# A change to a kernel

A Trainium2 kernel in raw Bass. Each change is traced through the code before it is run; then its result is given, and at the end why.

## The inputs

From the reference program:

~~~python
D_MODEL = 1024
BATCH = 1
SEQ = 512
DEPTH = 2
CHUNK = 64
Q_BLOCK = 128
EPS = 1e-6
GDN_WIDTH = D_MODEL // 2
GDN_HEAD_DIM = 128
GDN_HEADS = GDN_WIDTH // GDN_HEAD_DIM
CONV_K = 4
FOX_WIDTH = D_MODEL - GDN_WIDTH
FOX_HEAD_DIM = 64
FOX_HEADS = FOX_WIDTH // FOX_HEAD_DIM
MEM_TOKENS = 256
MEM_HEADS = 4
MEM_HEAD_DIM = D_MODEL // MEM_HEADS
PEER_HEADS = 8
PEER_KEYS = 128
PEER_EXPERTS = PEER_KEYS * PEER_KEYS
PEER_QDIM = 256
PEER_HALF = PEER_QDIM // 2
PEER_TOPK = 16
PEER_TOKEN_BLOCK = 128
IN_COLS = 3 * GDN_WIDTH + GDN_WIDTH + 2 * GDN_HEADS + 3 * FOX_WIDTH + FOX_HEADS
kernel_name = "hybrid_gdn_fox_peer_trunk"
_drawn_inputs = setup_inputs
def setup_inputs(seed: int = 0) -> dict:
    key = jax.random.key(seed)
    ks = jax.random.split(key, 26)
    nrm = jax.random.normal
    D = D_MODEL
    def gain(k, n):
        return 1.0 + 0.02 * nrm(k, (DEPTH, n), jnp.float32)
    dt = jnp.exp(jax.random.uniform(ks[5], (DEPTH, GDN_HEADS), jnp.float32,
                                    minval=np.log(1e-3), maxval=np.log(1e-1)))
    return {
        "x": nrm(ks[0], (BATCH, SEQ, D), jnp.float32),
        "mem": nrm(ks[1], (BATCH, MEM_TOKENS, D), jnp.float32),
        "mix_norm": gain(ks[2], D),
        "w_in": nrm(ks[3], (DEPTH, D, IN_COLS), jnp.float32) * D ** -0.5,
        "conv_w": nrm(ks[4], (DEPTH, CONV_K, 1, 3 * GDN_WIDTH), jnp.float32) * CONV_K ** -0.5,
        "a_log": jnp.log(jax.random.uniform(ks[6], (DEPTH, GDN_HEADS), jnp.float32, minval=1.0, maxval=16.0)),
        "dt_bias": dt + jnp.log(-jnp.expm1(-dt)),
        "gdn_out_norm": gain(ks[7], GDN_HEAD_DIM),
        "fox_q_norm": gain(ks[8], FOX_HEAD_DIM),
        "fox_k_norm": gain(ks[9], FOX_HEAD_DIM),
        "fox_f_bias": 2.0 + 0.5 * nrm(ks[10], (DEPTH, FOX_HEADS), jnp.float32),
        "w_out": nrm(ks[11], (DEPTH, D, D), jnp.float32) * D ** -0.5,
        "xattn_norm": gain(ks[12], D),
        "mem_norm": gain(ks[13], D),
        "w_mq": nrm(ks[14], (DEPTH, D, D), jnp.float32) * D ** -0.5,
        "w_mkv": nrm(ks[15], (DEPTH, D, 2 * D), jnp.float32) * D ** -0.5,
        "mq_norm": gain(ks[16], MEM_HEAD_DIM),
        "mk_norm": gain(ks[17], MEM_HEAD_DIM),
        "w_mo": nrm(ks[18], (DEPTH, D, D), jnp.float32) * D ** -0.5,
        "ffn_norm": gain(ks[19], D),
        "w_pq": nrm(ks[20], (DEPTH, D, PEER_HEADS * PEER_QDIM), jnp.float32) * D ** -0.5,
        "sub_keys": nrm(ks[21], (DEPTH, 2, PEER_HEADS, PEER_KEYS, PEER_HALF), jnp.float32) * PEER_HALF ** -0.5,
        "expert_u": nrm(ks[22], (DEPTH, PEER_EXPERTS, D), jnp.float32) * D ** -0.5,
        "expert_v": nrm(ks[23], (DEPTH, PEER_EXPERTS, D), jnp.float32) * PEER_HEADS ** -0.5,
    }
def setup_inputs(seed=0):
    import zlib
    import numpy as np
    out = dict(_drawn_inputs(seed))
    spreads = {}
    factors = {'xattn_norm': 3.627, 'mem_norm': 3.042, 'mq_norm': 3.55, 'mk_norm': 3.547}
    for name, (base, spread) in spreads.items():
        noise = np.random.default_rng([zlib.crc32(name.encode()), seed]).standard_normal(out[name].shape)
        drawn = base * np.exp(spread * noise) if base else spread * noise
        out[name] = __import__('jax').numpy.asarray(drawn.astype(out[name].dtype))
    for name, factor in factors.items():
        out[name] = (out[name] * factor).astype(out[name].dtype)
    return out
~~~

## The kernel

This version passes the check below. Parts that the changes do not touch are left out, as marked.

~~~python
import concourse.bass as bass
import numpy as np
from concourse import mybir
from contextlib import ExitStack
P = 128
D = 1024
SEQ = 512
DEPTH = 2
NT = SEQ // P
DC = D // P
CH = 64
GH = 4
# ... lines 13 to 17 left out
PH = 8
TOPK = 16
CONV_K = 4
NEXP_HI = 128
EPS = 1e-6
N_PAIRS = 11
# ... lines 24 to 41 stand in the diff
_at = 0
for _name, _n in (("mix", DC), ("xattn", DC), ("mem", DC), ("ffn", DC), ("conv", 12 * CONV_K), ("gdn_out", 1),
# ... lines 44 to 51 left out
CC = {}
# ... lines 53 to 61 left out
    same = (a // CH) == (b // CH)
# ... lines 63 to 82 left out
    return c
def trunk_kernel(nc, x, mem, weights, params, consts, keys, expert_u, expert_v, out):
# ... lines 85 to 91 stand in the diff
    ctx = ExitStack()
    with ctx:
        def sb(name, shape, dt=f32):
            return ctx.enter_context(nc.sbuf_tensor(name, shape, dt))
        def sem(name):
            return ctx.enter_context(nc.semaphore(name))
        X = sb("X", [P, NT, D])
# ... lines 99 to 107 left out
        PS = ctx.enter_context(nc.psum_tensor("PS", [P, 8, 512], f32))
        ident = cst[:, CC["ident"]:CC["ident"] + P]
# ... lines 110 to 114 left out
        iota = cst[:, CC["iota"]:CC["iota"] + P]
# ... lines 116 to 128 left out
        def area(name, offset, *dims, dt=f32):
            n = int(np.prod(dims))
            assert offset + n <= ARENA, (name, offset, dims)
            return nc.alloc_sbuf_tensor_at(name, [P, *dims], dt, offset=base + 4 * offset)[:]
        def area_r(name, offset, *dims):
            return area(name, offset, *dims, dt=f32r)
        def along(v, n):
            a = v.shape[1]
            return v.rearrange("p (a o) -> p a o", o=1).to_broadcast([P, a, n])
        def over(v, n):
            b = v.shape[1]
            return v.rearrange("p (o b) -> p o b", o=1).to_broadcast([P, n, b])
# ... lines 141 to 199 left out
        mem_hi, mem_lo = area_r("mem_hi", 16384, DC, MEM), area_r("mem_lo", 2048, DC, MEM)
# ... lines 201 to 203 left out
        xtmp = area("xtmp", 12288, 8, 512)
        h_hi, h_lo = area_r("h_hi", 0, DC, SEQ), area_r("h_lo", 4096, DC, SEQ)
# ... lines 206 to 221 stand in the diff
        v_hi, v_lo = area_r("v_hi", 0, QUAD, D), area_r("v_lo", 4096, QUAD, D)
        g_hi, g_lo = area_r("g_hi", 8192, QUAD, NG * P), area_r("g_lo", 9728, QUAD, NG * P)
# ... lines 224 to 230 stand in the diff
        top = sb("top", [P, 16, TOPK])
        topi = sb("topi", [P, 16, TOPK], u32)
# ... lines 233 to 239 stand in the diff
        own_place, layer_rows = places[:, 0:1], places[:, 1:2]
        act_index = area("act_index", 24320, N_SLOTS, dt=u32)
        place_f = area("place_f", 24448, N_SLOTS)
        x_loaded, const_loaded, out_stored = [sem(f"x_loaded{t}") for t in range(NT)], sem("const_loaded"), sem("out_stored")
        par_loaded, mem_loaded, keys_loaded = sem("par_loaded"), sem("mem_loaded"), sem("keys_loaded")
        w_loaded = [sem("w_loaded0"), sem("w_loaded1")]
        w_free = [sem("w_free0"), sem("w_free1")]
        layer_left, cleared, layer_entered = sem("layer_left"), sem("cleared"), sem("layer_entered")
        local = []
        def lsem(name):
            s = sem(name)
            local.append(s)
            return s
        stage_done = lsem("stage_done")
# ... lines 254 to 274 left out
        crow_saved, crow_loaded = lsem("crow_saved"), lsem("crow_loaded")
        fqk_hi_ready = lsem("fqk_hi_ready")
# ... lines 277 to 294 stand in the diff
        uhi_ready, ulo_ready, vhi_ready, vlo_ready = lsem("uhi_ready"), lsem("ulo_ready"), lsem("vhi_ready"), lsem("vlo_ready")
        act_done, gelu_done, wt_ready, whi_ready, wlo_ready = (lsem("act_done"), lsem("gelu_done"), lsem("wt_ready"),
# ... lines 297 to 299 left out
        (S_NORM1, S_PROJ, S_KQ, S_INV, S_SCAN, S_ONORM, S_FOX, S_OUT1, S_NORM2, S_XPROJ, S_XNORM,
         S_XATT, S_OUT2, S_NORM3, S_PQ, S_PICK, S_PEER) = range(17)
        def stage_end(eng, l, k):
            eng.drain().then_inc(stage_done, 1)
            eng.wait_ge(stage_done, 4 * (k + 1))
        def layer_end(eng, l):
            eng.sem_inc(layer_left, 1)
# ... lines 307 to 311 left out
        def _(sp):
# ... lines 313 to 316 left out
            with nc.sync.Fori(0, DEPTH) as l:
                w_layer = weights[bass.ds(l, 1)].rearrange("l q s p n -> (l q) s p n")
                for p in range(MIX_GROUPS):
# ... lines 320 to 325 left out
                    else:
                        sp.dma_start(wring[:, s].rearrange("p c n -> p (c n)"), w_layer[(p - 1) // 2, (p - 1) % 2]).then_inc(w_loaded[s], 16)
                with nc.sync.Fori(MIX_GROUPS // 2, N_PAIRS) as q:
                    for s in range(2):
                        sp.wait_ge(w_free[s], l * N_PAIRS + q + 1)
                        sp.dma_start(wring[:, s].rearrange("p c n -> p (c n)"),
                                     w_layer[bass.ds(q, 1), s].rearrange("q p n -> (q p) n")).then_inc(w_loaded[s], 16)
                u_layer = expert_u[bass.ds(l, 1)].rearrange("l i p n -> (l i) p n")
                v_layer = expert_v[bass.ds(l, 1)].rearrange("l (i p) n -> p (l i) n", p=P)
# ... lines 335 to 360 stand in the diff
                def load_pair(g, ks):
                    for k in ks:
                        half, r = k // QUAD, k % QUAD
                        if r == 0:
                            sp.wait_ge(wt_ready, g * PAIR + (k + 4))
                            load_gated(g * 2 + half, half)
                        sp.wait_ge(vhi_ready, g * PAIR + (k + 1))
                        sp.wait_ge(vlo_ready, g * PAIR + (k + 1))
# ... lines 369 to 377 left out
        def _(pe):
            mm = nc.tensor.matmul
# ... lines 380 to 389 left out
            def parts_product(bank_ap, a_hi, a_lo, b_hi, b_lo, first, final):
                mm(bank_ap, a_hi, b_hi, start=first, stop=False)
                mm(bank_ap, a_hi, b_lo, start=False, stop=False)
                return mm(bank_ap, a_lo, b_hi, start=False, stop=final)
# ... lines 394 to 425 left out
            def row_sums(base, lhsTs, squares):
                for i, lhsT in enumerate(lhsTs):
                    pe.wait_ge(sq_ready, base + i + 1)
                    mm(PS[0:NROW, 0, :], lhsT, squares[:, (base + i) % 2, :], start=i == 0, stop=i == len(lhsTs) - 1).then_inc(ss_done, 1)
            def spread_rows(base, rs_count, heads_of, rows, n=SEQ):
                pe.wait_ge(rs_ready, rs_count)
                for i, lhsTs in enumerate(heads_of):
# ... lines 433 to 436 left out
                    for half, lhsT in enumerate(lhsTs):
                        last = mm(PS[half * part:(half + 1) * part, 2 + i % 4, 0:n], lhsT, rows[:, 0:n], start=True, stop=True)
# ... lines 439 to 446 stand in the diff
                stage_end(pe, l, S_NORM1)
                def small_product(c, m):
                    return parts_product(PS[0:16, 7, :], w_hi[:, c % WCHUNKS, 0:16], w_lo[:, c % WCHUNKS, 0:16],
# ... lines 450 to 470 left out
                def qk_row_sum(i):
# ... lines 472 to 474 left out
                    at = i if i < 8 else 8 + 2 * (i - 8)
# ... lines 476 to 760 left out
                for t in range(NT):
                    if t >= 2:
                        pe.wait_ge(sc_stored, t - 1)
                    for k in range(16):
                        last = mm(PS[:, 4 * (t % 2) + k // 4, (k % 4) * P:(k % 4 + 1) * P], qp[:, k, t * P:(t + 1) * P], keys_sb[:, k, :],
                                  start=True, stop=True)
# ... lines 767 to 807 stand in the diff
                    pe.wait_ge(vhi_ready, g * PAIR + (k + 1 + QUAD))
                    pe.wait_ge(whi_ready, g * PAIR + (k + 1))
                    pe.wait_ge(vlo_ready, g * PAIR + (k + 1 + QUAD))
                    pe.wait_ge(wlo_ready, g * PAIR + (k + 3))
                    for i in range(2 * NG):
                        t, half = i // 2, i % 2
                        ts, hs = slice(t * P, (t + 1) * P), slice(half * 512, (half + 1) * 512)
# ... lines 815 to 830 left out
        def _(act):
# ... lines 832 to 863 left out
            for t in range(NT):
                act.wait_ge(x_loaded[t], 16)
                squares(t, X[:, t:t + 1], 1)
# ... lines 867 to 876 stand in the diff
                    split_w(l, p // 2, p % 2, LATE)
                def split_early(p):
                    split_w(l, p // 2, p % 2, EARLY)
                def raw_store(p):
                    for i in range(4 * (p - 1), 4 * p):
                        act.wait_ge(proj_done, i + 1)
                        fn(raw[:, i, 3:RW], PS[:, i % 8, :], ACT.Copy).then_inc(raw_stored, 1)
# ... lines 884 to 967 left out
                for t in range(NT):
                    act.dma_start(gb[:, :, t * P:(t + 1) * P],
                                  grow_dram[t * GH:(t + 1) * GH, :].rearrange("(o h) n -> o h n", o=1).to_broadcast([P, GH, P])).then_inc(gb_loaded, 16)
                stage_end(act, l, S_PROJ)
                act.wait_ge(gb_loaded, 16 * NT)
                fn(glast[:, :, :], gb[:, :, CH - 1:SEQ:CH], ACT.Exp)
                for t in range(NT):
                    act.wait_ge(diff_ready, t + 1)
                    fn(tmp[:, 0, :], tmp[:, 0, :], ACT.Exp, bias=zero_col, scale=-1.0)
                    fn(tmp[:, 1, :], tmp[:, 1, :], ACT.Exp)
                    act.drain().then_inc(decay_ready, 1)
                for h in range(GH):
# ... lines 980 to 985 stand in the diff
                    if k >= 6:
                        act.wait_ge(inv_done, k - 1)
                    fn(tmp[:, 2 + k % 2, :], PS[:, k % 2, :], ACT.Copy).then_inc(p_stored, 1)
                stage_end(act, l, S_INV)
                def uw_store(t):
# ... lines 991 to 993 left out
                    fn(u_tok[:, t, 0:2 * P].rearrange("p (h n) -> p h n", n=P), pair[:, :, 1, :], ACT.Copy).then_inc(uw_by_act, 1)
                def state_half(n):
                    act.wait_ge(state_done[0], n)
                    fn(tmp[:, n, 0:2 * P], PS[:, 2 * ((n - 1) % 2), 0:2 * P], ACT.Copy).then_inc(state_by_act, 1)
# ... lines 998 to 1044 left out
                stage_end(act, l, S_FOX)
                split_first(l, PAIR_OUT, x_hi, yT)
# ... lines 1047 to 1052 stand in the diff
                rstd(NT, NT + MT).then_inc(rstd_ready, NT + MT)
                stage_end(act, l, S_NORM2)
                split_first(l, PAIR_MQ, x_hi, hT)
                for i in range(DC // 2):
                    fn(mem_hi[:, 2 * i:2 * i + 2, :], memT[:, 2 * i:2 * i + 2, :], ACT.Copy).then_inc(x_hi_ready, 1)
                group_banks = [range(4), range(4, 8), range(8, 12), range(12, 16), range(16, 18), range(18, 20)]
                for g, banks in enumerate(group_banks):
# ... lines 1060 to 1107 left out
                split_first(l, PAIR_PQ, h_hi, hT)
                for g in range(4):
                    split_w(l, PAIR_PQ + g // 2, g % 2, LATE)
                    if g < 3:
                        split_w(l, PAIR_PQ + (g + 1) // 2, (g + 1) % 2, EARLY)
# ... lines 1113 to 1188 stand in the diff
                        act.wait_ge(v_loaded[k % QUAD], g * 32 + 16 * (k // QUAD) + 16)
                        act.wait_ge(tile_used, g * PAIR + (k + 1))
                        fn(v_hi[:, k % QUAD, :], v_raw[:, k % QUAD, :], ACT.Copy).then_inc(vhi_ready, 1)
                    def split_gated(k):
                        act.wait_ge(wt_ready, g * PAIR + (k + 9))
                        act.wait_ge(tile_used, g * PAIR + (k + 1))
                        fn(g_hi[:, k % QUAD, :], wt_ring[:, k % 2, :], ACT.Copy).then_inc(whi_ready, 1)
# ... lines 1196 to 1203 left out
        def _(dve):
# ... lines 1205 to 1238 left out
            def split_x(x0, dst, src, hi, step=1):
                for i in range(DC // step):
                    cs = slice(i * step, (i + 1) * step)
                    dve.wait_ge(x_hi_ready, x0 + i + 1)
                    v.tensor_tensor(dst[:, cs, :], src[:, cs, :], hi[:, cs, :].bitcast(f32), ALU.subtract).then_inc(x_lo_ready, 1)
# ... lines 1244 to 1247 left out
            v.tensor_reduce(own_place, gate0[:], AX.X, ALU.add)
# ... lines 1249 to 1251 left out
            with nc.vector.Fori(0, DEPTH) as l:
                dve.wait_ge(par_loaded, l * 16 + 16)
# ... lines 1254 to 1259 stand in the diff
                def convolve(m):
                    dve.wait_ge(raw_stored, m + 9)
# ... lines 1262 to 1269 left out
                def make_selectors():
# ... lines 1271 to 1275 left out
                    for shift in (0, LOW_ROW):
                        at = NROW2 - 1 + shift
# ... lines 1278 to 1313 left out
                def square_low(i):
# ... lines 1315 to 1324 left out
                    v.tensor_tensor(sq_lo[:, i % 2, :], sq_f[:, i % 2, :], sq_hi[:, i % 2, :].bitcast(f32), ALU.subtract).then_inc(sq_ready, 1)
                def apply_qk(i, rs):
                    x_i = qk_items[i]
                    if i < 8:
                        v.tensor_tensor(x_i, x_i, rs, ALU.mult).then_inc(normed, 1)
# ... lines 1330 to 1335 stand in the diff
                for m in range(4):
                    convolve(m)
# ... lines 1338 to 1517 left out
                add_residual(8)
                stage_end(dve, l, S_OUT2)
# ... lines 1520 to 1525 stand in the diff
                    dve.drain()
                    v.match_replace(scratch, best_v[:, 0:8], values, NEG)
                    v.max_index(best_i[:, 0:8], best_v[:, 0:8], values)
                    dve.drain()
# ... lines 1530 to 1538 stand in the diff
                        v.tensor_tensor(cand.rearrange("p (a b) -> p a b", b=TOPK), along(top[:, 2 * h, :], TOPK),
# ... lines 1540 to 1591 stand in the diff
                v.tensor_scalar(place_f[:], place_f[:], layer_rows, float(SEQ), ALU.subtract, ALU.mult)
                dve.drain()
                v.tensor_scalar(act_index[:], place_f[:], own_place, None, ALU.add)
                dve.drain().then_inc(index_ready, 1)
                with v.Fori(0, NEXP_HI // PAIR) as g:
                    def gated_acts(k):
                        half, r = k // QUAD, k % QUAD
                        if r == 0:
                            dve.wait_ge(gate_loaded[half], g * 16 + 16)
# ... lines 1601 to 1612 stand in the diff
                    def low_values(k):
                        dve.wait_ge(vhi_ready, g * PAIR + (k + 1 + QUAD))
                        v.tensor_tensor(v_lo[:, k % QUAD, :], v_raw[:, k % QUAD, :], v_hi[:, k % QUAD, :].bitcast(f32), ALU.subtract).then_inc(vlo_ready, 1)
                    def gathered_value(k):
                        r = k % GATHERS
                        dve.drain()
                        dve.wait_ge(row_gathered[r], l * (16 * N_SLOTS // GATHERS) + g * (16 * PAIR // GATHERS) + 16 * (k // GATHERS + 1))
                        v.scalar_tensor_tensor(X[:, 0, :], v_rows[r][:], w0[:, bass.ds(g * PAIR + k, 1)], X[:, 0, :],
                                               ALU.mult, ALU.add).then_inc(macs_done, 1)
                    def gathered_weights(half):
                        slots = bass.ds(g * PAIR + half * PAIR // 2, PAIR // 2)
                        dve.wait_ge(act_gathered[half], l * (16 * N_SLOTS // 2) + g * (16 * PAIR // 2) + 16 * PAIR // 2)
# ... lines 1625 to 1632 left out
                for i in range(2 * NG):
                    t, half = i // 2 + 1, i % 2
# ... lines 1635 to 1641 left out
        def _(pool):
            g = nc.gpsimd
            pool.wait_ge(const_loaded, 16)
            def split_w(q, s, cols=512):
                for c in range(DC):
                    pool.wait_ge(w_hi_ready, q * (2 * DC) + (s * DC + c + 1))
                    g.tensor_tensor(w_lo[:, c % WCHUNKS, 0:cols], wring[:, s, c, 0:cols], w_hi[:, c % WCHUNKS, 0:cols].bitcast(f32),
                                    ALU.subtract).then_inc(w_lo_ready, 1)
                pool.drain().then_inc(w_free[s], 1)
# ... lines 1651 to 1657 stand in the diff
                split_w(0, 1)
                with g.Fori(1, MIX_GROUPS // 2) as q:
# ... lines 1660 to 1678 left out
                for k in range(4 * LEVELS):
# ... lines 1680 to 1685 left out
                    g.tensor_tensor(tmp[:, k % 2, :].rearrange("p (h n) -> p h n", n=P),
                                    A[:, t, :].rearrange("p (h n) -> p h n", n=P), over(level(k // 4), GH), ALU.mult).then_inc(lev_ready, 1)
# ... lines 1688 to 1691 left out
                for k, pairs in ((S_OUT1, [PAIR_OUT]), (S_NORM2, []), (S_XPROJ, [PAIR_MQ, PAIR_MK, PAIR_MV]), (S_XNORM, []), (S_XATT, []),
                                 (S_OUT2, [PAIR_MO]), (S_NORM3, [])):
                    for q in pairs:
# ... lines 1695 to 1697 left out
                pool.dma_start(keys_sb.rearrange("p k n -> p (k n)"), keys[bass.ds(l, 1)].rearrange("l p n -> (l p) n")).then_inc(keys_loaded, 16)
# ... lines 1699 to 1713 stand in the diff
                        g.indirect_dma_start(act0[:, k:k + 1], None, acts_by_place,
                                             bass.IndirectOffsetOnAxis(act_index[:, k:k + 1], 0)).then_inc(act_gathered[half_group % 2], 16)
                def gather_row(k):
                    if k >= GATHERS:
                        pool.wait_ge(macs_done, k - GATHERS + 1)
                    g.indirect_dma_start(v_rows[k % GATHERS][:], None, value_rows,
                                         bass.IndirectOffsetOnAxis(row_index[:, k:k + 1], 0)).then_inc(row_gathered[k % GATHERS], 16)
                value_rows = expert_v.rearrange("l e d -> (l e) d")
                acts_by_place = acts_dram.rearrange("i p (n o) -> (i p n) o", o=1)
                for slot in range(2):
                    pool.wait_ge(act_saved[slot], 16 * NEXP_HI // 2)
# ... lines 1725 to 1778 left out
~~~

## The check

Each version is built for the chip and then run in the instruction-level simulator with its race detector on. The run must end, and the outputs must be finite and agree with the reference within bounds. A version can fail by a data race, a semaphore race, a deadlock, NaN or inf, wrong values, a read of memory that it has not written, or a refusal by the build. The simulator fills memory that was never written with NaN and refuses most reads of bytes that still belong to an earlier tile.

## Change 1, to the kernel above

~~~diff
--- before.py
+++ after.py
@@ -24,18 +24,15 @@
 PAIR_VS, PAIR_OUT, PAIR_MQ, PAIR_MK, PAIR_MV, PAIR_MO, PAIR_PQ = 3, 4, 5, 6, 7, 8, 9
 WCHUNKS = 4
 NEG = -1e30
-HOT = 4
-HOTS = P // HOT
-GATE_CHUNKS = 4
-U_SPREAD = 16
-U_PICK = 20
-U_FIRST = NEXP_HI - (NT - 1) * (U_PICK + U_SPREAD)
+U_RING = 4
+LOWS_TO_BEST, LOWS_OF_DENSE, LOWS_OF_GATHERED = 9, 30, 15
+PICK_ORDER = (1, 2, 3, 0)
+SCATTERS = 8
 NG = NT - 1
 GATHERS = 4
 MIX_GROUPS = 8
 N_QK = 16
 N_SLOTS = P
-HOTS_PER_U = HOTS // U_SPREAD
 QUAD = 4
 PAIR = 2 * QUAD
 PC = {}
@@ -85,7 +82,7 @@
     f32, u32 = mybir.dt.float32, mybir.dt.uint32
     ALU, ACT, AX = mybir.AluOpType, mybir.ActivationFunctionType, mybir.AxisListType
     f32r = mybir.dt.float32r
-    gates_dram = nc.dram_tensor("gates_dram", (NG - 1, P, NEXP_HI, P), f32, kind="Internal").ap()
+    gates_dram = nc.dram_tensor("gates_dram", (NG, P, NEXP_HI, P), f32, kind="Internal").ap()
     crow_dram = nc.dram_tensor("crow_dram", (NT * FH, P), f32, kind="Internal").ap()
     grow_dram = nc.dram_tensor("grow_dram", (NT * GH, P), f32, kind="Internal").ap()
     acts_dram = nc.dram_tensor("acts_dram", (NEXP_HI, P, SEQ), f32, kind="Internal").ap()
@@ -206,16 +203,22 @@
         qp = area("qp", 28744, 16, SEQ)
         keys_sb = area("keys_sb", 16384, 16, P)
         scores = area("scores", 18432, NT, 16 * P)
-        hot_own = area("hot", 8192, 2, 2, HOT * P)
-        def hot(t, s):
-            return hot_own[:, s] if s < 2 else scores[:, t, (s - 2) * 2 * HOT * P:(s - 1) * 2 * HOT * P].rearrange("p (k n) -> p k n", k=2)
-        u_raw = area("u_raw", 10240, 2, DC * P)
-        u_hi, u_lo = area_r("u_hi", 12288, 2, DC * P), area_r("u_lo", 14336, 2, DC * P)
+        u_raw_0, u_hi_0, u_lo_0 = area("u_raw", 10240, 2, DC * P), area_r("u_hi", 12288, 2, DC * P), area_r("u_lo", 14336, 2, DC * P)
+        u_raw_2, u_hi_2, u_lo_2 = area("u_raw2", 26624, 2, DC * P), area_r("u_hi2", 28672, 2, DC * P), area_r("u_lo2", 30720, 2, DC * P)
+        def ring_of(first, second, slot):
+            return first[:, slot] if slot < 2 else second[:, slot - 2]
+        def u_raw(slot):
+            return ring_of(u_raw_0, u_raw_2, slot)
+        def u_hi(slot):
+            return ring_of(u_hi_0, u_hi_2, slot)
+        def u_lo(slot):
+            return ring_of(u_lo_0, u_lo_2, slot)
         act_ring = area("act_ring", 16384, 2, SEQ)
         picked = area("picked", 17408, 3, P)
         digitf = area("digitf", 17792, 2, P)
         digits = area("digits", 18048, 2, P, dt=u32)
-        gstage = area("gstage", 26624, NEXP_HI, P)
+        gate_place, gate_value = area("gate_place", 32768, NG, P, dt=u32), area("gate_value", 33152, NG, P)
+        zeros = area("zeros", 32384, 2 * P)
         rest = area("rest", 43008, 4, P)
         cand = area("cand", 43520, 2 * P)
         cand2 = area("cand2", 43776, 2 * P)
@@ -224,7 +227,7 @@
         wt_ring = area("wt_ring", 11264, 2, NG * P)
         v_raw = area("v_raw", 18432, QUAD, D)
         saved_ring = [area("saved0", 22528, QUAD, NG * P), area("saved1", 12032, QUAD, NG * P)]
-        gate_ring = [area("gates0", 43008, NG - 1, QUAD * P), area("gates1", 13568, NG - 1, QUAD * P)]
+        gate_ring = [area("gates0", 43008, NG, QUAD * P), area("gates1", 33600, NG, QUAD * P)]
         v_rows = [area(f"v_row{r}", at, D) for r, at in enumerate((14592, 15616, 16640, 24576))]
         act0 = area("act0", 24064, N_SLOTS)
         w0 = area("w0", 24192, N_SLOTS)
@@ -233,7 +236,6 @@
         topf = sb("topf", [P, 16, TOPK])
         best = sb("best", [P, PH, TOPK])
         besti = sb("besti", [P, PH, TOPK], u32)
-        pickT = sb("pickT", [P, 3, P])
         gate0 = sb("gate0", [P, N_SLOTS])
         row_index = sb("row_index", [P, N_SLOTS], u32)
         places = sb("places", [P, 2])
@@ -277,18 +279,17 @@
         gemm_done = lsem("gemm_done")
         xg_done, xg_stored = lsem("xg_done"), lsem("xg_stored")
         sc_done, sc_stored = lsem("sc_done"), lsem("sc_stored")
-        gate_diff, gate_exp, picks_ready, pickT_done, pickT_stored = (lsem("gate_diff"), lsem("gate_exp"), lsem("picks_ready"),
-                                                                      lsem("pickT_done"), lsem("pickT_stored"))
+        gate_diff, gate_exp, picks_ready = lsem("gate_diff"), lsem("gate_exp"), lsem("picks_ready")
+        zeros_ready, gates_zeroed, scatter_room = lsem("zeros_ready"), lsem("gates_zeroed"), lsem("scatter_room")
         x_hi_ready, x_lo_ready = lsem("x_hi_ready"), lsem("x_lo_ready")
         w_hi_ready, w_lo_ready, w_used = lsem("w_hi_ready"), lsem("w_lo_ready"), lsem("w_used")
-        hot_ready, spread_done, spread_stored = lsem("hot_ready"), lsem("spread_done"), lsem("spread_stored")
+        gates_scattered = [sem("gates_scattered0"), sem("gates_scattered1")]
         bc_done = lsem("bc_done")
         index_ready, macs_done = lsem("index_ready"), lsem("macs_done")
         act_gathered = [sem("act_gathered0"), sem("act_gathered1")]
         row_gathered = [sem(f"row_gathered{r}") for r in range(GATHERS)]
-        gates_out = lsem("gates_out")
         act_saved = [lsem("act_saved0"), lsem("act_saved1")]
-        u_loaded = [lsem("u_loaded0"), lsem("u_loaded1")]
+        u_loaded = [lsem(f"u_loaded{r}") for r in range(U_RING)]
         v_loaded = [lsem(f"v_loaded{r}") for r in range(QUAD)]
         gate_loaded = [lsem("gate_loaded0"), lsem("gate_loaded1")]
         saved_loaded = [lsem("saved_loaded0"), lsem("saved_loaded1")]
@@ -335,26 +336,31 @@
                 def load_u(n, slot):
                     sp.wait_ge(uhi_ready, n + 1)
                     sp.wait_ge(ulo_ready, n + 1)
-                    sp.dma_start(u_raw[:, slot], u_layer[bass.ds(n, 1)].rearrange("i p n -> (i p) n")).then_inc(u_loaded[slot], 16)
+                    sp.dma_start(u_raw(slot), u_layer[bass.ds(n, 1)].rearrange("i p n -> (i p) n")).then_inc(u_loaded[slot], 16)
                 sp.wait_ge(stage_done, 4 * (S_NORM3 + 1))
                 sp.dma_start(par[:], params[DEPTH - 1]).then_inc(par_loaded, 16)
-                with nc.sync.Fori(0, NEXP_HI // 2) as j:
-                    for slot in range(2):
-                        load_u(j * 2 + slot, slot)
+                for slot in range(2):
+                    load_u(slot, slot)
+                sp.wait_ge(stage_done, 4 * (S_PQ + 1))
+                for slot in range(2, U_RING):
+                    load_u(slot, slot)
+                with nc.sync.Fori(1, NEXP_HI // U_RING) as j:
+                    for slot in range(U_RING):
+                        load_u(j * U_RING + slot, slot)
                 gates_by_row = gates_dram.rearrange("t p i c -> p t (i c)")
                 def load_gated(quad, half):
                     sp.dma_start(gate_ring[half], gates_by_row[:, :, bass.ds(quad * (QUAD * P), QUAD * P)]).then_inc(gate_loaded[half], 16)
                     sp.dma_start(saved_ring[half], acts_dram[bass.ds(quad * QUAD, QUAD), :, P:SEQ].rearrange("i p n -> p i n")).then_inc(saved_loaded[half], 16)
                 def load_v(n, r):
                     sp.dma_start(v_raw[:, r], v_layer[:, bass.ds(n, 1), :].rearrange("p o n -> p (o n)")).then_inc(v_loaded[r], 16)
-                sp.wait_ge(picks_ready, NG)
-                sp.wait_ge(spread_done, 4 + (NG - 1) * HOTS)
-                sp.wait_ge(gates_out, 16 * GATE_CHUNKS * (NG - 1))
+                sp.wait_ge(index_ready, 1)
+                for r in range(QUAD):
+                    load_v(r, r)
                 for slot in range(2):
                     sp.wait_ge(act_saved[slot], 16 * QUAD // 2)
+                for half in range(2):
+                    sp.wait_ge(gates_scattered[half], l * (8 * NG * P) + 8 * NG * P)
                 load_gated(0, 0)
-                for r in range(QUAD):
-                    load_v(r, r)
                 sp.wait_ge(stage_done, 4 * (S_PICK + 1))
                 for slot in range(2):
                     sp.wait_ge(act_saved[slot], 16 * NEXP_HI // 2)
@@ -439,8 +445,7 @@
                     last.then_inc(bc_done, 1)
             pe.wait_ge(const_loaded, 16)
             with nc.tensor.Fori(0, DEPTH) as l:
-                pe.sem_inc(act_done, 2)
-                pe.sem_inc(spread_done, 4)
+                pe.sem_inc(act_done, U_RING)
                 pe.sem_inc(w_used, WCHUNKS)
                 pe.sem_inc(tile_used, QUAD)
                 norm_transposes(0, NT)
@@ -767,41 +772,18 @@
                     last.then_inc(sc_done, 1)
                 pe.drain().then_inc(stage_done, 1)
                 def expert_acts(n, slot):
-                    pe.wait_ge(uhi_ready, n + 3)
-                    pe.wait_ge(ulo_ready, n + 3)
+                    pe.wait_ge(uhi_ready, n + (U_RING + 1))
+                    pe.wait_ge(ulo_ready, n + (U_RING + 1))
                     pe.wait_ge(gelu_done, n + 1)
                     for c in range(DC):
                         cs = slice(c * P, (c + 1) * P)
-                        last = parts_product(PS[:, slot, :], u_hi[:, slot, cs], u_lo[:, slot, cs], h_hi[:, c, :], h_lo[:, c, :],
+                        last = parts_product(PS[:, slot, :], u_hi(slot)[:, cs], u_lo(slot)[:, cs], h_hi[:, c, :], h_lo[:, c, :],
                                              c == 0, c == DC - 1)
                     last.then_inc(act_done, 1)
                 pe.wait_ge(sc_stored, NT - 1)
-                with nc.tensor.Fori(0, U_FIRST // 2) as j:
-                    for slot in range(2):
-                        expert_acts(j * 2 + slot, slot)
-                for t in range(NG):
-                    u0 = U_FIRST + t * (U_PICK + U_SPREAD)
-                    with nc.tensor.Fori(0, U_PICK // 2 - 1) as j:
-                        for slot in range(2):
-                            expert_acts(j * 2 + (u0 + slot), slot)
-                    expert_acts(u0 + U_PICK - 2, 0)
-                    pe.wait_ge(picks_ready, t + 1)
-                    for k in range(3):
-                        last = nc.tensor.transpose(PS[:, 4, k * P:(k + 1) * P], picked[:, k, :], ident)
-                    last.then_inc(pickT_done, 1)
-                    expert_acts(u0 + U_PICK - 1, 1)
-                    with nc.tensor.Fori(0, U_SPREAD // 2) as j:
-                        for slot in range(2):
-                            expert_acts(j * 2 + (u0 + U_PICK + slot), slot)
-                            for m in range(HOTS_PER_U):
-                                ring = slot * HOTS_PER_U + m
-                                step = j * (2 * HOTS_PER_U) + (t * HOTS + ring)
-                                pe.wait_ge(hot_ready, step + 1)
-                                pe.wait_ge(spread_stored, step + 1)
-                                for e in range(HOT):
-                                    es = slice(e * P, (e + 1) * P)
-                                    last = mm(PS[:, 5 + ring % 2, es], hot(t + 1, ring % 4)[:, 1, es], hot(t + 1, ring % 4)[:, 0, es], start=True, stop=True)
-                                last.then_inc(spread_done, 1)
+                with nc.tensor.Fori(0, NEXP_HI // U_RING) as j:
+                    for slot in range(U_RING):
+                        expert_acts(j * U_RING + slot, slot)
                 stage_end(pe, l, S_PICK)
                 def expert_values(g, k, first, final):
                     r = k % QUAD
@@ -867,10 +849,9 @@
             rstd(0, NT)
             with nc.scalar.Fori(0, DEPTH) as l:
                 act.sem_inc(raw_stored, 8)
-                act.sem_inc(gelu_done, 2)
-                act.sem_inc(uhi_ready, 2)
+                act.sem_inc(gelu_done, U_RING)
+                act.sem_inc(uhi_ready, U_RING)
                 act.sem_inc(vhi_ready, QUAD)
-                act.sem_inc(spread_stored, 2)
                 act.drain().then_inc(rstd_ready, NT)
                 stage_end(act, l, S_NORM1)
                 def split_late(p):
@@ -980,6 +961,10 @@
                     if h >= 2:
                         act.wait_ge(qd_ready, h - 1)
                     fn(tmp[:, 6 + h % 2, :], gb[:, h, :], ACT.Exp).then_inc(eg_ready, 1)
+                act.wait_ge(zeros_ready, 1)
+                for t in range(NG):
+                    act.dma_start(gates_dram[t].rearrange("p i c -> p (i c)").rearrange("p (r n) -> p r n", n=2 * P),
+                                  zeros.rearrange("p (o n) -> p o n", o=1).to_broadcast([P, NEXP_HI // 2, 2 * P])).then_inc(gates_zeroed, 16)
                 stage_end(act, l, S_KQ)
                 for k in range(4, 4 * LEVELS):
                     act.wait_ge(p_done, k - 3)
@@ -1047,6 +1032,7 @@
                 split_w(l, PAIR_OUT, 0, LATE)
                 split_w(l, PAIR_OUT, 1, range(DC))
                 stage_end(act, l, S_OUT1)
+                act.wait_ge(gates_zeroed, 16 * NG)
                 squares(NT, X, NT)
                 act.wait_ge(mem_loaded, l * 16 + 16)
                 squares(2 * NT, memx, MT)
@@ -1113,76 +1099,44 @@
                     for b in range(4 * g, 4 * g + 4):
                         act.wait_ge(xg_done, 20 + b + 1)
                         fn(qp[:, b, :], PS[:, b % 8, :], ACT.Copy).then_inc(xg_stored, 1)
-                def split_u(n, half_n, slot):
-                    act.wait_ge(u_loaded[slot], half_n * 16 + 16)
+                def split_u(n, round_n, slot):
+                    act.wait_ge(u_loaded[slot], round_n * 16 + 16)
                     act.wait_ge(act_done, n + 1)
-                    fn(u_hi[:, slot, :], u_raw[:, slot, :], ACT.Copy).then_inc(uhi_ready, 1)
-                def gelu(n, slot):
-                    act.wait_ge(act_done, n + 3)
-                    fn(act_ring[:, slot, :], PS[:, slot, :], ACT.Gelu_apprx_tanh).then_inc(gelu_done, 1)
+                    fn(u_hi(slot), u_raw(slot), ACT.Copy).then_inc(uhi_ready, 1)
                 def gelu_saved(n, half_n, slot, first=False):
                     if not first:
-                        act.wait_ge(act_saved[slot], half_n * 16)
-                    gelu(n, slot)
-                    act.wait_ge(gelu_done, n + 3)
-                    act.dma_start(acts_dram[bass.ds(n, 1)].rearrange("i p n -> (i p) n"), act_ring[:, slot]).then_inc(act_saved[slot], 16)
-                def acts_step(j, slot, first=False, final=False):
-                    if not final:
-                        split_u(j * 2 + (slot + 2), j + 1, slot)
-                    gelu_saved(j * 2 + slot, j, slot, first)
-                def gates_store(t, i):
-                    n = NEXP_HI // GATE_CHUNKS
-                    act.dma_start(gates_dram[t, :, bass.ds(i * n, n), :].rearrange("j i t -> j (i t)"),
-                                  gstage[:, bass.ds(i * n, n), :].rearrange("j i t -> j (i t)")).then_inc(gates_out, 16)
+                        act.wait_ge(act_saved[slot % 2], half_n * 16)
+                    act.wait_ge(act_done, n + (U_RING + 1))
+                    fn(act_ring[:, slot % 2, :], PS[:, slot, :], ACT.Gelu_apprx_tanh).then_inc(gelu_done, 1)
+                    act.wait_ge(gelu_done, n + (U_RING + 1))
+                    act.dma_start(acts_dram[bass.ds(n, 1)].rearrange("i p n -> (i p) n"), act_ring[:, slot % 2]).then_inc(act_saved[slot % 2], 16)
+                def acts_round(j, first=False, final=False):
+                    for slot in range(U_RING):
+                        if not final:
+                            split_u(j * U_RING + (slot + U_RING), j + 1, slot)
+                        gelu_saved(j * U_RING + slot, j * 2 + slot // 2, slot, first and slot < 2)
+                def gate_exps(i):
+                    act.wait_ge(gate_diff, i + 1)
+                    fn(picked[:, 2, :], picked[:, 2, :], ACT.Exp).then_inc(gate_exp, 1)
                 split_u(0, 0, 0)
                 split_u(1, 0, 1)
                 for t in range(NT):
                     act.wait_ge(sc_done, t + 1)
                     fn(scores[:, t, :], PS[:, 4 * (t % 2):4 * (t % 2) + 4, :].rearrange("p b n -> p (b n)"), ACT.Copy).then_inc(sc_stored, 1)
                 stage_end(act, l, S_PQ)
-                for slot in range(2):
-                    acts_step(0, slot, first=True)
-                with nc.scalar.Fori(1, U_FIRST // 2 - 1) as j:
-                    for slot in range(2):
-                        acts_step(j, slot)
-                act.wait_ge(gate_diff, 1)
-                fn(picked[:, 2, :], picked[:, 2, :], ACT.Exp).then_inc(gate_exp, 1)
-                for slot in range(2):
-                    acts_step(U_FIRST // 2 - 1, slot)
-                for t in range(NG):
-                    j0 = (U_FIRST + t * (U_PICK + U_SPREAD)) // 2
-                    pairs = U_PICK // 2
-                    if t:
-                        with nc.scalar.Fori(0, GATE_CHUNKS) as j:
-                            gates_store(t - 1, j)
-                            for slot in range(2):
-                                acts_step(j + j0, slot)
-                    with nc.scalar.Fori(GATE_CHUNKS if t else 0, pairs - 1) as j:
-                        for slot in range(2):
-                            acts_step(j + j0, slot)
-                    act.wait_ge(gate_diff, t + 2)
-                    fn(picked[:, 2, :], picked[:, 2, :], ACT.Exp).then_inc(gate_exp, 1)
-                    acts_step(pairs - 1 + j0, 0)
-                    act.wait_ge(pickT_done, t + 1)
-                    fn(pickT[:, 0:3, :].rearrange("p k n -> p (k n)"), PS[:, 4, 0:3 * P], ACT.Copy).then_inc(pickT_stored, 1)
-                    acts_step(pairs - 1 + j0, 1)
-                    if t:
-                        act.wait_ge(gates_out, 16 * GATE_CHUNKS * t)
-                    def spread_pair(j, final=False):
-                        for slot in range(2):
-                            acts_step(j + (j0 + pairs), slot, final=final)
-                            for m in range(HOTS_PER_U):
-                                ring = slot * HOTS_PER_U + m
-                                step = j * (2 * HOTS_PER_U) + ring
-                                act.wait_ge(spread_done, step + (t * HOTS + 5))
-                                fn(gstage[:, :, bass.ds(step * HOT, HOT)],
-                                   PS[:, 5 + ring % 2, :].rearrange("p (e i) -> p i e", i=P), ACT.Copy).then_inc(spread_stored, 1)
-                    last_pair = t == NG - 1
-                    with nc.scalar.Fori(0, U_SPREAD // 2 - last_pair) as j:
-                        spread_pair(j)
-                    if last_pair:
-                        spread_pair(U_SPREAD // 2 - 1, final=True)
-                    act.wait_ge(spread_stored, 2 + (t + 1) * HOTS)
+                for slot in range(2, U_RING):
+                    split_u(slot, 0, slot)
+                rounds = [(2 + i * LOWS_OF_DENSE + LOWS_TO_BEST + U_RING - 1) // U_RING for i in range(NT)]
+                acts_round(0, first=True)
+                at = 1
+                for i in range(NT):
+                    with nc.scalar.Fori(at, rounds[i]) as j:
+                        acts_round(j)
+                    gate_exps(i)
+                    at = rounds[i]
+                with nc.scalar.Fori(at, NEXP_HI // U_RING - 1) as j:
+                    acts_round(j)
+                acts_round(NEXP_HI // U_RING - 1, final=True)
                 stage_end(act, l, S_PICK)
                 with nc.scalar.Fori(0, NEXP_HI // PAIR) as g:
                     def split_v(k):
@@ -1254,6 +1208,7 @@
                 dve.sem_inc(wt_ready, PAIR)
                 dve.sem_inc(vlo_ready, QUAD)
                 dve.sem_inc(wlo_ready, 2)
+                dve.sem_inc(ulo_ready, U_RING)
                 norm(0, X, NT, "mix", hT)
                 stage_end(dve, l, S_NORM1)
                 split_x(XP_MIX, x_lo, hT, x_hi)
@@ -1330,6 +1285,8 @@
                     else:
                         v.scalar_tensor_tensor(x_i, x_i, pcol("fox_q" if i < 12 else "fox_k"), rs, ALU.mult, ALU.mult).then_inc(normed, 1)
                 qk_items = [conv[:, i, :] for i in range(8)] + [raw[:, 16 + i, 3:RW] for i in range(8)]
+                v.memset(zeros, 0.0)
+                dve.drain().then_inc(zeros_ready, 1)
                 make_selectors()
                 dve.wait_ge(pad_zeroed, 1)
                 soft_arguments()
@@ -1520,6 +1477,12 @@
                 norm(2 * NT + MT, X, NT, "ffn", hT)
                 stage_end(dve, l, S_NORM3)
                 split_x(XP_PQ, h_lo, hT, h_hi)
+                def low_u(n):
+                    dve.wait_ge(uhi_ready, n + (U_RING + 1))
+                    slot = n % U_RING
+                    v.tensor_tensor(u_lo(slot), u_raw(slot), u_hi(slot).bitcast(f32), ALU.subtract).then_inc(ulo_ready, 1)
+                for n in range(2):
+                    low_u(n)
                 stage_end(dve, l, S_PQ)
                 def top16(values, scratch, best_v, best_i):
                     v.max(best_v[:, 0:8], values)
@@ -1530,9 +1493,14 @@
                     v.max(best_v[:, 8:16], scratch)
                     dve.drain()
                     v.max_index(best_i[:, 8:16], best_v[:, 8:16], scratch)
-                for t in range(NT):
+                n_low = 2
+                for i, t in enumerate(PICK_ORDER):
+                    start = n_low
                     for k in range(16):
                         top16(scores[:, t, k * P:(k + 1) * P], rest[:, k % 4, :], top[:, k, :], topi[:, k, :])
+                        if k % 3 == 2:
+                            low_u(n_low)
+                            n_low += 1
                     dve.drain()
                     v.tensor_copy(topf[:], topi[:])
                     for h in range(PH):
@@ -1540,52 +1508,73 @@
                                         over(top[:, 2 * h + 1, :], TOPK), ALU.add)
                         dve.drain()
                         top16(cand, cand2, best[:, h, :], besti[:, h, :])
+                        if h % 2 == 1:
+                            low_u(n_low)
+                            n_low += 1
+                    assert n_low == start + LOWS_TO_BEST
                     dve.drain()
                     flat = besti[:].rearrange("p h k -> p (h k)")
                     v.tensor_scalar(digits[:, 0, :], flat, 4, None, ALU.logical_shift_right)
                     v.tensor_scalar(digits[:, 1, :], flat, 15, None, ALU.bitwise_and)
-                    if t >= 2:
-                        dve.wait_ge(pickT_done, t - 1)
                     v.tensor_tensor(picked[:, 2, :].rearrange("p (h k) -> p h k", k=TOPK), best[:],
                                     best[:, :, 0:1].to_broadcast([P, PH, TOPK]), ALU.subtract)
                     dve.drain().then_inc(gate_diff, 1)
                     v.tensor_copy(digitf[:], digits[:])
                     dve.drain()
+                    low_u(n_low)
+                    n_low += 1
+                    side_hot = scores[:, t, :].rearrange("p (k a) -> p k a", a=TOPK)
                     for side in range(2):
-                        side_hot = scores[:, t, :].rearrange("p (k a) -> p k a", a=TOPK)
                         v.tensor_tensor(side_hot, along(digitf[:, side, :], TOPK), over(iota[:, 0:TOPK], P), ALU.is_equal)
                         dve.drain()
                         for h in range(PH):
                             v.tensor_tensor(side_hot[:, h * TOPK:(h + 1) * TOPK, :], side_hot[:, h * TOPK:(h + 1) * TOPK, :],
                                             over(topf[:, 2 * h + side, :], TOPK), ALU.mult)
                         dve.drain()
+                        low_u(n_low)
                         v.tensor_reduce(picked[:, side, :], side_hot, AX.X, ALU.add)
                         dve.drain()
-                    dve.wait_ge(gate_exp, t + 1)
+                        low_u(n_low + 1)
+                        n_low += 2
+                    dve.wait_ge(gate_exp, i + 1)
                     gate = picked[:, 2, :].rearrange("p (h k) -> p h k", k=TOPK)
                     v.tensor_reduce(rsum[:, 0:PH], gate, AX.X, ALU.add)
                     dve.drain()
                     v.reciprocal(rinv[:, 0:PH], rsum[:, 0:PH])
                     dve.drain()
+                    low_u(n_low)
+                    n_low += 1
                     if t == 0:
                         v.tensor_tensor(gate0.rearrange("p (h k) -> p h k", k=TOPK), gate, along(rinv[:, 0:PH], TOPK), ALU.mult)
                         v.scalar_tensor_tensor(digitf[:, 0, :], picked[:, 0, :], float(P), picked[:, 1, :], ALU.mult, ALU.add)
                         dve.drain()
                         v.tensor_scalar(row_index[:], digitf[:, 0, :], layer_rows, None, ALU.add)
                         dve.drain().then_inc(index_ready, 1)
+                        assert n_low == start + LOWS_OF_GATHERED
                         continue
                     v.tensor_tensor(gate, gate, along(rinv[:, 0:PH], TOPK), ALU.mult)
-                    dve.drain().then_inc(picks_ready, 1)
-                    dve.wait_ge(pickT_stored, t)
-                    with v.Fori(0, HOTS // 4) as j:
-                        for k in range(4):
-                            dve.wait_ge(spread_done, j * 4 + ((t - 1) * HOTS + k + 1))
-                            for e in range(HOT):
-                                es = slice(e * P, (e + 1) * P)
-                                hi_key, lo_key, gate_col = (pickT[:, r, bass.ds(j * (4 * HOT) + k * HOT + e, 1)] for r in range(3))
-                                v.tensor_scalar(hot(t, k)[:, 0, es], iota, hi_key, gate_col, ALU.is_equal, ALU.mult)
-                                last = v.tensor_scalar(hot(t, k)[:, 1, es], iota, lo_key, None, ALU.is_equal)
-                            last.then_inc(hot_ready, 1)
+                    v.tensor_scalar(digitf[:, 0, :], picked[:, 0, :], float(P), own_place, ALU.mult, ALU.add)
+                    dve.drain()
+                    v.scalar_tensor_tensor(digitf[:, 0, :], picked[:, 1, :], float(NEXP_HI * P), digitf[:, 0, :], ALU.mult, ALU.add)
+                    dve.drain()
+                    v.tensor_scalar(gate_place[:, t - 1, :], digitf[:, 0, :], float((t - 1) * P * NEXP_HI * P), None, ALU.add)
+                    same_place = scores[:, t, :].rearrange("p (k n) -> p k n", n=P)
+                    for h in range(PH):
+                        slots = slice(h * TOPK, (h + 1) * TOPK)
+                        v.tensor_tensor(same_place, along(digitf[:, 0, slots], P), over(digitf[:, 0, :], TOPK), ALU.is_equal)
+                        dve.drain()
+                        v.tensor_tensor(same_place, same_place, over(picked[:, 2, :], TOPK), ALU.mult)
+                        dve.drain()
+                        low_u(n_low)
+                        n_low += 1
+                        v.tensor_reduce(gate_value[:, t - 1, slots], same_place, AX.X, ALU.add)
+                        dve.drain().then_inc(picks_ready, 1)
+                        if h < PH - 1:
+                            low_u(n_low)
+                            n_low += 1
+                    assert n_low == start + LOWS_OF_DENSE
+                for n in range(n_low, NEXP_HI):
+                    low_u(n)
                 stage_end(dve, l, S_PICK)
                 v.tensor_copy(place_f[:], row_index[:])
                 dve.drain()
@@ -1601,12 +1590,8 @@
                             dve.wait_ge(saved_loaded[half], g * 16 + 16)
                         dve.wait_ge(wlo_ready, g * PAIR + (k + 1))
                         wt, saved = wt_ring[:, k % 2, :], saved_ring[half][:, r, :]
-                        last = (NG - 1) * P
-                        v.tensor_tensor(wt[:, 0:last].rearrange("p (t c) -> p t c", c=P),
-                                        saved[:, 0:last].rearrange("p (t c) -> p t c", c=P),
-                                        gate_ring[half][:, :, r * P:(r + 1) * P], ALU.mult)
-                        v.tensor_tensor(wt[:, last:NG * P], saved[:, last:NG * P],
-                                        gstage[:, bass.ds(g * PAIR + k, 1), :].rearrange("p o c -> p (o c)"), ALU.mult).then_inc(wt_ready, 1)
+                        v.tensor_tensor(wt.rearrange("p (t c) -> p t c", c=P), saved.rearrange("p (t c) -> p t c", c=P),
+                                        gate_ring[half][:, :, r * P:(r + 1) * P], ALU.mult).then_inc(wt_ready, 1)
                     def low_part(k):
                         dve.wait_ge(whi_ready, g * PAIR + (k + 1))
                         v.tensor_tensor(g_lo[:, k % QUAD, :], wt_ring[:, k % 2, :], g_hi[:, k % QUAD, :].bitcast(f32), ALU.subtract).then_inc(wlo_ready, 1)
@@ -1651,7 +1636,6 @@
             for s in range(2):
                 pool.sem_inc(w_free[s], 1)
             with g.Fori(0, DEPTH) as l:
-                pool.sem_inc(ulo_ready, 2)
                 stage_end(pool, l, S_NORM1)
                 g.memset(raw[:, 0:12, 0:CONV_K - 1], 0.0).then_inc(pad_zeroed, 1)
                 split_w(0, 0, cols=16)
@@ -1699,15 +1683,20 @@
                 for q in (PAIR_PQ, PAIR_PQ + 1):
                     for s in range(2):
                         split_w(q, s)
-                def split_u(n, slot):
-                    pool.wait_ge(uhi_ready, n + 3)
-                    g.tensor_tensor(u_lo[:, slot, :], u_raw[:, slot, :], u_hi[:, slot, :].bitcast(f32), ALU.subtract).then_inc(ulo_ready, 1)
-                for slot in range(2):
-                    split_u(slot, slot)
                 stage_end(pool, l, S_PQ)
-                with g.Fori(1, NEXP_HI // 2) as j:
-                    for slot in range(2):
-                        split_u(j * 2 + slot, slot)
+                gates_by_place = gates_dram.rearrange("t p i (c o) -> (t p i c) o", o=1)
+                for t in range(NG):
+                    for h in range(PH):
+                        pool.wait_ge(picks_ready, t * PH + h + 1)
+                        done = t * PH + h
+                        if done:
+                            for half in range(2):
+                                pool.wait_ge(gates_scattered[half], l * (8 * NG * P) + 8 * TOPK * done)
+                                pool.sem_inc(scatter_room, 1)
+                        for k in range(h * TOPK, (h + 1) * TOPK):
+                            group = k // SCATTERS
+                            g.indirect_dma_start(gates_by_place, bass.IndirectOffsetOnAxis(gate_place[:, t, k:k + 1], 0),
+                                                 gate_value[:, t, k:k + 1], None).then_inc(gates_scattered[group % 2], 16)
                 stage_end(pool, l, S_PICK)
                 def gather_acts(half_group):
                     for k in range(half_group * (PAIR // 2), (half_group + 1) * (PAIR // 2)):
~~~

### Trace

1. The diff in order.
 - Constants: HOT, U_SPREAD and GATE_CHUNKS go. U_RING=4, the LOWS counts, PICK_ORDER=(1,2,3,0) and SCATTERS=8 arrive.
 - gates_dram grows to NG planes.
 - Arena: u_raw/u_hi/u_lo get slots 2 and 3 at 26624/28672/30720. gate_place 32768, gate_value 33152, zeros 32384. gate_ring holds 3 planes, at 43008 and 33600. hot and gstage go, and so does pickT outside the arena.
 - Semaphores: six go; zeros_ready, gates_zeroed, scatter_room, two gates_scattered and two more u_loaded arrive.
 - SP: four-slot u loads, new waits before load_v and load_gated.
 - PE: plain expert loop over banks 0-3; no transposes or one-hot matmuls.
 - ACT: priming counts, DMA zeroing of gates_dram, rounds with gate_exps.
 - DVE: takes over low_u, computes places and duplicate-summed gates; PEER multiply becomes one instruction.
 - Pool: drops split_u and scatters gates.

2. Are the low_u counts right? Sixteen k with `k % 3 == 2` give 2,5,8,11,14, so 5; odd h give 4; total 9 = LOWS_TO_BEST. Then 1 + 2·2 + 1 gives 15 for t=0. Dense adds 8 + 7, giving 30. Total 2+90+15=107; the tail does 107..127. All asserts hold.

3. Does the u ring stay ordered? Primes are 4 on act_done (PE), gelu_done and uhi_ready (ACT) and ulo_ready (DVE, now its only incrementer). `load_u(n)` needs uhi and ulo at n+1, so split and low of n-4 are done. `split_u(n)` needs act_done n+1, so expert n-4 is done; that expert itself waited for low n-4, so u_hi has no reader left. `low_u(n)` waits uhi n+5, which follows split n and, through it, expert n-4, so u_lo is free. Slot 0: n=0 passes on primes; n=4 needs counts 5; n=124 needs 125. u_loaded: split 4 in round 0 waits 1·16+16=32, its second load; split 127 in round 30 waits 512, its 32nd. Closed.

4. PSUM: `expert_acts(n)` waits gelu_done n+1, meaning gelu(n-4) has left bank n%4. At the start the banks 0-3 held score tiles 0 and 2; `pe.wait_ge(sc_stored, NT - 1)` gives 3 stores, so tile 2 is out. Tile 3 is in banks 4-7, which the experts do not touch. No collision.

5. Can ACT and DVE block each other at gate_exps? rounds=(14+30i)//4 = 3, 11, 18, 26. Before gate_diff i DVE needs splits through 10+30i = 10, 40, 70, 100. Before its gate_exp wait it needs 15, 45, 75, 105. ACT reaches gate_exps having split through 4·rounds+3 = 15, 47, 75, 107. ACT's gelus in those rounds need experts through 11, 43, 71, 103, hence lows through the same numbers, and DVE issues 15, 45, 75, 105 before blocking. For i=0, gelu 11 needs low 11, which comes after gate_diff but before the gate_exp wait. i=2 has exactly 75 against 75. No cycle.

6. act_ring: gelu n on ring slot%2 waits 16·(2j+slot//2), the exact number of earlier stores on that ring; only slots 0 and 1 of round 0 skip. One store is in flight per semaphore. SP's 32 means n=0,2 and n=1,3 are stored, as the first gated load needs.

7. Early starts across S_PQ. Slots 2 and 3 overlap qp (28744..36936). SP loads them after `stage_done` 4·(S_PQ+1), and ACT splits them after its stage_end; PE's drain-increment follows its last qp read. low_u(0) and low_u(1) run before S_PQ, but after ACT's split_u(0,1), which follows every xg store, hence the last projection matmul. ACT issues those splits before the score copies, so DVE's stage_end is reachable.

8. SP loads before S_PICK ends. gates0 covers 43008..44544, over rest, cand and cand2; v_raw and saved0 cover scores tiles 0 to 2. `sp.wait_ge(index_ready, 1)` comes from the t=0 iteration, which PICK_ORDER puts last, after a drain. After it DVE only runs low_u. act_index and row gathers follow later stages. Closed.

9. Zeroing. `v.memset(zeros, 0.0)`, drain, zeros_ready; ACT waits, then three DMAs of 64·256 = 16384 elements per partition, matching 128·128. About 128·64/16=512 runs per engine is far below the 65,535 limit the Trainium skill gives in its DMA descriptors page. ACT waits 48 before its S_NORM2 end, so qp and u_lo2 reuse of 32384 is safe and the scatters come later. Does another mix-stage area hold 32384..32640? Those declarations are left out; nothing printed shows an overlap. raw reaches 28744 only if it starts at 16384, which is not shown.

10. Place arithmetic. Index = (t-1)·2097152 + lo·16384 + hi·128 + token; layout (t p i c) has p = lo key, i = hi key, c = token. picked[0] is hi, since row_index uses it times P. own_place is the token, by its use in act_index. The top is below 6291456, under 2^24, which the Trainium skill's VectorE page gives as the exact range.

11. Do repeated destinations corrupt gates? In one DMA the 128 partitions have 128 distinct tokens. Within a head the 16 pairs are distinct experts. Different heads may pick one expert: gate_value sums all equal places, so every writer carries the total. Before each head Pool waits 128·done on both halves; a head issues 8 scatters per half, 8·16=128. Intermediate counts are never used, so the shared-semaphore hazard of the DMA page is avoided. Layer total per half is 192·16=3072 = 8·3·128, and SP waits l·3072+3072. scatter_room has no waiter; only Pool raises it.

12. DVE hazards. same_place is compared, drained, multiplied, drained, reduced, drained, then picks_ready. gate_place precedes several drains before the first picks_ready. picked[:,2] passes to ACT after a drain and returns by gate_exp. digitf is rewritten only after drained reads. Pool consumes picks in order t=0..2, matching dense tiles 1..3, at counts up to 24.

13. PEER: wt viewed as [P,3,128], saved [P,3,128], gate_ring [P,3,128] agree. gates1 33600..35136 clears gate_value's end 33536, and gstage, formerly live there, is gone.

14. Space: gates0 now ends at 44544, where cand2 ended at 44032. `assert offset + n <= ARENA` decides it, and ARENA is left out, so no total can be formed. pickT frees 1536 bytes elsewhere. Net semaphore growth is one.

15. Every handoff printed closes. The riskiest new accesses are the repeated scatters, closed by the `8 * TOPK * done` wait, and the round counts, closed in step 5. What stays open is the unseen occupancy of zeros and the arena end. The forecast is a pass.

Verdict before the run: it passes the check (chance of passing: 80 in 100).

### Result

The version passed the check. It also gave the right result on a Trainium2 chip.

## Why change 1 passed

A near version failed with a data race:

~~~text
RaceCondition: Single-core race (core 0)
WRITE(gates_dram) without proper synchronization with prior op WRITE(gates_dram) that updates gates_scattered1 to 496, but this WRITE only waited on gates_scattered1 >= 384. Both are SDMA packets (numbered per (queue, engine) ring, over the whole run, in the order their producers registered them): prior is packet #64 on SWDGE queue 0 (qPoolDynamic) engine 14; current is packet #71 on SWDGE queue 0 (qPoolDynamic) engine 14: same ring (engine 14), but no packet from #64 up to (not including) #71 carries DMB or WB, and a bit on the later packet itself orders nothing before it. Remedy: DMB or WB o [cut]
[cut]
~~~

From that version to this one:

~~~diff
--- before.py
+++ after.py
@@ -1689,10 +1689,11 @@
                     for h in range(PH):
                         pool.wait_ge(picks_ready, t * PH + h + 1)
+                        done = t * PH + h
+                        if done:
+                            for half in range(2):
+                                pool.wait_ge(gates_scattered[half], l * (8 * NG * P) + 8 * TOPK * done)
+                                pool.sem_inc(scatter_room, 1)
                         for k in range(h * TOPK, (h + 1) * TOPK):
-                            issued = t * P + k
-                            group = issued // SCATTERS
-                            if group >= 2 and issued % SCATTERS == 0:
-                                pool.wait_ge(gates_scattered[group % 2], l * (8 * NG * P) + 16 * SCATTERS * (group // 2))
-                                pool.sem_inc(scatter_room, 1)
+                            group = k // SCATTERS
                             g.indirect_dma_start(gates_by_place, bass.IndirectOffsetOnAxis(gate_place[:, t, k:k + 1], 0),
                                                  gate_value[:, t, k:k + 1], None).then_inc(gates_scattered[group % 2], 16)
~~~

The easiest place to break is two scatters to one gate word. One head's 16 slots name distinct experts, but two heads of a token can pick the same one, so writes from different heads can hit one address of `gates_dram`. The Trainium skill's DMA page says that a DMA's write is not ordered after an earlier DMA's write, even through the same engine, and that only the full completion count shows that data has landed.

The passing code waits at each head boundary on both halves, for `8 * TOPK * done`. At head 4 of the first tile that is 512 on each, so all 64 earlier scatters have landed. Within a head no two places coincide.

The near version waited at the start of each group of 8 from group 2 on, on `gates_scattered[group % 2]` only. Group 7 waited for 384 on semaphore 1. Group 8, the first of head 4, waited for 512 on semaphore 0 alone. The message fits: 496 is the 31st increment, the seventh scatter of group 7, slot 62 of head 3. The later write, whose last wait on semaphore 1 was 384, is likely slot 69 in group 8, seven packets on. The message names the first write's count; the second slot is inferred. A chip run of the near version: not run.

The trace in hindsight. The forecast was right. Step 11 decided it: repeats come only from different heads, and Pool waits 128·done on both halves. Recounted, 8·16=128 per head and half and 192·16=3072 per layer and half. Steps 9 and 14 rested on left-out lines, the occupancy of `zeros` and the value of ARENA; step 14 was left open rather than guessed. The result settles both as far as the check goes: the build accepted the arena, and the simulator reported no conflict on `zeros`. The counts in steps 2 and 5 (107 lows, rounds 3, 11, 18, 26) also hold.

To carry over. To carry over, when indirect scatters may name one address from different batches, check that each batch is ordered after the completion of all the earlier batches, not just of those that raise the semaphore of its own parity.
